# A change to a kernel

A Trainium2 kernel in raw Bass. Each change is traced through the code before it is run; then its result is given, and at the end why.

## The inputs

From the reference program:

~~~python
D_MODEL = 1024
BATCH = 1
SEQ = 512
DEPTH = 2
DEC_BATCH = 1
DEC_SEQ = 64
PAST_LEN = 512
CHUNK = 64
N_MIXERS = 2
N_SSD_LAYERS = (DEPTH + 1) // 2
N_CMLP_LAYERS = DEPTH // 2
SSD_D_INNER = 2 * D_MODEL
SSD_HEAD_DIM = 64
SSD_HEADS = SSD_D_INNER // SSD_HEAD_DIM
SSD_GROUPS = 8
SSD_STATE = 128
SSD_CONV = 4
SSD_CONV_DIM = SSD_D_INNER + 2 * SSD_GROUPS * SSD_STATE
SSD_IN_DIM = SSD_D_INNER + SSD_CONV_DIM + SSD_HEADS
CM_BLOCK = 128
CM_WIDTH = 2 * D_MODEL
CM_GROUPS = 8
FFN_HIDDEN = 4 * D_MODEL
DN_ALPHA = (2 * DEPTH) ** 0.25
DN_BETA = (8 * DEPTH) ** -0.25
LN_EPS = 1e-5
kernel_name = "hybrid_ssd_chunk_gmlp_streaming_step"
_drawn_inputs = setup_inputs
def setup_inputs(seed: int = 0) -> dict:
    key = jax.random.key(seed)
    ks = jax.random.split(key, 32)
    f32 = jnp.float32
    def nrm(k, shape, scale):
        return jax.random.normal(k, shape, f32) * scale
    nS, nC = N_SSD_LAYERS, N_CMLP_LAYERS
    dt0 = jnp.exp(jax.random.uniform(ks[8], (nS, SSD_HEADS), f32, np.log(1e-3), np.log(1e-1)))
    dt_bias = dt0 + jnp.log(-jnp.expm1(-dt0))
    return {
        "x_prompt": nrm(ks[0], (BATCH, SEQ, D_MODEL), 1.0),
        "x_sample": nrm(ks[1], (DEC_BATCH, DEC_SEQ, D_MODEL), 1.0),
        "state_ssm": nrm(ks[2], (nS, DEC_BATCH, SSD_HEADS, SSD_HEAD_DIM, SSD_STATE), 0.5),
        "state_conv": nrm(ks[3], (nS, DEC_BATCH, SSD_CONV - 1, SSD_CONV_DIM), 1.0),
        "ssd_w_in": nrm(ks[4], (nS, D_MODEL, SSD_IN_DIM), D_MODEL ** -0.5),
        "ssd_conv_w": nrm(ks[5], (nS, SSD_CONV, SSD_CONV_DIM), SSD_CONV ** -0.5),
        "ssd_conv_b": nrm(ks[6], (nS, SSD_CONV_DIM), 0.02),
        "ssd_dt_bias": dt_bias,
        "ssd_a_log": jnp.log(jax.random.uniform(ks[9], (nS, SSD_HEADS), f32, 1.0, 16.0)),
        "ssd_d": 1.0 + nrm(ks[10], (nS, SSD_HEADS), 0.1),
        "ssd_norm_w": 1.0 + nrm(ks[11], (nS, SSD_D_INNER), 0.02),
        "ssd_w_out": nrm(ks[12], (nS, SSD_D_INNER, D_MODEL), SSD_D_INNER ** -0.5 * DN_BETA),
        "cm_w_in": nrm(ks[13], (nC, D_MODEL, 2 * CM_WIDTH), D_MODEL ** -0.5),
        "cm_b_in": nrm(ks[14], (nC, 2 * CM_WIDTH), 0.02),
        "cm_ln_g": 1.0 + nrm(ks[15], (nC, CM_WIDTH), 0.02),
        "cm_ln_b": nrm(ks[16], (nC, CM_WIDTH), 0.02),
        "cm_w_s": nrm(ks[17], (nC, CM_GROUPS, CM_BLOCK, CM_BLOCK), CM_BLOCK ** -0.5),
        "cm_b_s": 1.0 + nrm(ks[18], (nC, CM_GROUPS, CM_BLOCK), 0.1),
        "cm_w_out": nrm(ks[19], (nC, CM_WIDTH, D_MODEL), CM_WIDTH ** -0.5 * DN_BETA),
        "ffn_w1": nrm(ks[20], (DEPTH, D_MODEL, FFN_HIDDEN), D_MODEL ** -0.5),
        "ffn_w2": nrm(ks[21], (DEPTH, FFN_HIDDEN, D_MODEL), FFN_HIDDEN ** -0.5 * DN_BETA),
        "ln1_g": 1.0 + nrm(ks[22], (DEPTH, D_MODEL), 0.02),
        "ln1_b": nrm(ks[23], (DEPTH, D_MODEL), 0.02),
        "ln2_g": 1.0 + nrm(ks[24], (DEPTH, D_MODEL), 0.02),
        "ln2_b": nrm(ks[25], (DEPTH, D_MODEL), 0.02),
    }
def setup_inputs(seed=0):
    import zlib
    import numpy as np
    out = dict(_drawn_inputs(seed))
    spreads = {}
    factors = {'ssd_norm_w': 7.215, 'cm_ln_g': 2.752, 'cm_ln_b': 2.901}
    for name, (base, spread) in spreads.items():
        noise = np.random.default_rng([zlib.crc32(name.encode()), seed]).standard_normal(out[name].shape)
        drawn = base * np.exp(spread * noise) if base else spread * noise
        out[name] = __import__('jax').numpy.asarray(drawn.astype(out[name].dtype))
    for name, factor in factors.items():
        out[name] = (out[name] * factor).astype(out[name].dtype)
    return out
~~~

## The kernel

This version passes the check below. Parts that the changes do not touch are left out, as marked.

~~~python
from contextlib import ExitStack
import concourse.bass as bass
from concourse import mybir
F32 = mybir.dt.float32
F32R = mybir.dt.float32r
ALU = mybir.AluOpType
ACT = mybir.ActivationFunctionType
P = 128
D = 1024
KT = D // P
TP, TS = 512, 64
T = TP + TS
HT = T // 2
TX = T + 2
UNIT = 1024
RING = 4
HALO = 3
RAW = HALO + TP + HALO + TS
CONV = RAW - HALO
GROUPS, HPG, HD, NST = 8, 4, 64, 128
HEADS = GROUPS * HPG
Q = 128
# ... lines 23 to 25 left out
BLK = 128
NTOK = 5
V_BANK = [0, 2, 1, 3, 4]
V2_AT = 16 * T - 4 * NTOK * P
CMW = 2048
U_SSD = 1
U_WOUT = U_SSD + 6 * GROUPS
U_FFN0 = U_WOUT + 16
U_V = U_FFN0 + 64
U_U = U_V + 16
U_CMOUT = U_U + 16
U_FFN1 = U_CMOUT + 16
UNITS = U_FFN1 + 64
PV_CONV = 0
PV_GRP = PV_CONV + GROUPS * 20
PV_BU = PV_GRP + GROUPS * 4
# ... lines 42 to 48 stand in the diff
ORDER = [0, 4, 1, 2, 3]
def cols(n):
    c = ORDER[n]
    return c * Q, (TS if c == 4 else Q)
def slot_turn(u):
    return (u if u < U_V else u - 16) // 2
FFN_BLOCKS = [("up", 0), ("up", 1), ("down", 0), ("up", 2), ("down", 1), ("up", 3), ("down", 2), ("down", 3)]
class Semaphores:
    def __init__(self, sem):
        self.tick_zero = sem("tick_zero")
        self.w_in0 = sem("w_in0")
        self.w_in1 = sem("w_in1")
# ... lines 61 to 65 left out
        self.slot_evac0 = sem("slot_evac0")
# ... lines 67 to 148 left out
        self.d_mean = sem("d_mean")
        self.d_var = sem("d_var")
        self.d_ln = sem("d_ln")
        self.d_rstd = sem("d_rstd")
        self.d_mr = sem("d_mr")
        self.gain_ready = sem("gain_ready")
        self.cd_ready = sem("cd_ready")
        self.t_ready = sem("t_ready")
        self.rl_ready = sem("rl_ready")
        self.rn_scaled = sem("rn_scaled")
        self.rn_centred = sem("rn_centred")
        self.rn_ready = sem("rn_ready")
# ... lines 161 to 168 stand in the diff
        self.v_done = sem("v_done")
        self.v_bias = sem("v_bias")
        self.v_gelu = sem("v_gelu")
        self.v_stat = sem("v_stat")
        self.v_mv = sem("v_mv")
# ... lines 174 to 183 stand in the diff
        self.s_bias = sem("s_bias")
        self.uv_ready = sem("uv_ready")
        self.uv_hi = sem("uv_hi")
        self.uv_lo = sem("uv_lo")
class Memory:
    def __init__(self, nc, ctx):
        base = (nc.sbuf_base + 63) // 64 * 64
        end = nc.sbuf_usable_end
        self.at = base
        def put(name, shape, dt=F32, offset=None):
            n = 4
            for s in shape[1:]:
                n *= s
            where = self.at if offset is None else (offset + 31) // 32 * 32
            assert where + n <= end, (name, where + n - end)
            if offset is None:
                self.at += (n + 31) // 32 * 32
            return nc.alloc_sbuf_tensor_at(name, shape, dt, offset=where)
        self.xh_ext = put("xh", [P, KT, TX], F32R)
        self.xl_ext = put("xl", [P, KT, TX], F32R)
        self.xh = self.xh_ext[:, :, 0:T]
        self.xl = self.xl_ext[:, :, 0:T]
        h0 = self.at
        self.hh = put("hh", [P, 16, T], F32R)
        l0 = self.at
        self.hl = put("hl", [P, 16, T], F32R)
# ... lines 210 to 213 left out
        self.pv = put("pv", [P, PV_N])
        self.ident = put("ident", [P, P])
        self.ones = put("ones", [P, P])
# ... lines 217 to 221 left out
        t0 = self.at
# ... lines 223 to 250 left out
        self.dec = put("dec", [P, 2, HPG, Q], offset=h0 + 14 * T * 4)
        self.yo = put("yo", [P, 2, 2, Q], offset=l0 + 14 * T * 4)
        self.xr = put("xr", [P, KT, T], offset=t0)
        self.dtt = put("dtt", [P, 8, T], offset=t0 + 2 * RAW * 4)
        row = T * 4
        self.r = put("r", [P, KT, T], offset=t0)
        self.rl = put("rl", [P, 2, T], offset=t0 + 8 * row)
        self.hq = put("hq", [P, 2, T], offset=t0 + 10 * row)
        self.s1 = put("s1", [P, 2, HT], offset=t0 + 12 * row)
        self.s2 = put("s2", [P, 2, HT], offset=t0 + 13 * row)
        self.msq = put("msq", [P, 2, HT], offset=t0 + 14 * row)
        self.rstd = put("rstd", [P, 2, HT], offset=t0 + 15 * row)
        self.mr = put("mr", [P, 2, HT], offset=t0 + 16 * row)
        self.na = put("na", [P, 4, HT], offset=t0 + 17 * row)
        self.xf = put("xf", [P, 4, HT], offset=t0 + 19 * row)
        self.sqm = put("sqm", [P, 2, T], offset=t0 + 21 * row)
        self.ta = put("ta", [P, 2, T], offset=t0 + 23 * row)
# ... lines 268 to 275 stand in the diff
        self.v2 = put("v2", [P, 2, 16 * T], offset=h0)
        self.bb = put("bb", [P, CMW], offset=l0)
# ... lines 278 to 284 stand in the diff
        self.bsb = put("bsb", [P, 8, BLK], offset=g0)
        g0 += 8 * BLK * 4
        self.ug = put("ug", [P, 2, T], offset=g0)
        g0 += 2 * row
        self.sb = put("sb", [P, 2, T], offset=g0)
        g0 += 2 * row
        self.vst = put("vst", [P, NTOK, 4, 6], offset=g0)
        g0 += NTOK * 4 * 6 * 4
        self.vmv = put("vmv", [P, NTOK, 2], offset=g0)
        g0 += 64
        self.vrs = put("vrs", [P, NTOK, 1], offset=g0)
        self.ps = ctx.enter_context(nc.psum_tensor("ps", [P, 8, 512], F32))
        self.acum_dram = nc.dram_tensor("acum_scratch", [HEADS, T], F32).ap()
        self.sem = S = Semaphores(lambda name: ctx.enter_context(nc.semaphore(name)))
        self.w_in = [S.w_in0, S.w_in1, S.w_in2, S.w_in3]
        self.slot_evac = [S.slot_evac0, S.slot_evac1]
        self.x_in = [S.x_in0, S.x_in1, S.x_in2, S.x_in3]
        self.vrow_out = [S.vrow_out0, S.vrow_out1]
def wait(engine, sem, value):
    if not isinstance(value, int) or value > 0:
        engine.wait_ge(sem, value)
def one(t, i):
    if isinstance(i, int):
        return t[:, i]
    v = t[:, bass.ds(i, 1)]
    if len(v.shape) == 3:
        return v.rearrange("p a t -> p (a t)")
    if len(v.shape) == 4:
        return v.rearrange("p a b t -> p (a b) t")
    return v.rearrange("p a b c t -> p (a b) c t")
# ... lines 315 to 340 left out
def pv_pair(m, n):
    at = PV_LN + 16 * n
    return m.pv[:, at:at + KT], m.pv[:, at + KT:at + 2 * KT]
def gain_bias_columns(m, n):
    at = PV_LN + 16 * n
    return m.pv[:, at:at + 2 * KT].rearrange("p (j k) -> p k j", j=2)
def gain_and_bias(m, n, k):
    at = PV_LN + 16 * n + k
# ... lines 349 to 359 left out
def repeat(ap, n):
    return ap.unsqueeze(1).to_broadcast([ap.shape[0], n, ap.shape[1]])
def sync_program(sp, m, A):
    S = m.sem
    sp.dma_start(m.wraw[:, 0], A["wstream"][0]).then_inc(m.w_in[0], 16)
    for n in range(4):
        sp.dma_start(m.xr[:, 2 * n:2 * n + 2], A["x"][:, 2 * n:2 * n + 2]).then_inc(m.x_in[n], 16)
        if n == 2:
            sp.dma_start(m.wraw[:, 1], A["wstream"][1]).then_inc(m.w_in[1], 16)
    for u in range(2, RING):
        sp.dma_start(m.wraw[:, u], A["wstream"][u]).then_inc(m.w_in[u], 16)
    def load(u, s):
        sp.wait_ge(S.gemm_done, u - 3)
        src = A["wstream"][u] if isinstance(u, int) else A["wstream"][bass.ds(u, 1)].rearrange("a p n -> p (a n)")
        sp.dma_start(m.wraw[:, s], src).then_inc(m.w_in[s], 16)
# ... lines 375 to 391 left out
    S = m.sem
# ... lines 393 to 459 left out
def tensor_program(pe, m, A):
    S = m.sem
    mm = pe.matmul
    def products(out, w, k, x, start, stop):
        w_hi, w_lo = m.wh[:, w, k * P:(k + 1) * P], m.wl[:, w, k * P:(k + 1) * P]
        mm(out, w_hi, x[0], start=start, stop=False)
        mm(out, w_hi, x[1], start=False, stop=False)
        return mm(out, w_lo, x[0], start=False, stop=stop)
    def unit(u, w, turn, xh, xl, each=None, half=half_of):
        s = w % 2
        pe.wait_ge(S.w_ready, u + 1)
        wait(pe, m.slot_evac[s], turn)
        steps = [(h, k) for h in range(2) for k in range(KT)] if each is None else \
            [(h, k) for k in range(KT) for h in range(2)]
        for h, k in steps:
            if each is not None and h == 0:
                each(k)
            x = half(xh, k, h), half(xl, k, h)
            last = products(m.ps[:, 2 * s + h, 0:x[0].shape[-1]], w, k, x, k == 0, k == KT - 1)
        last.then_inc(S.gemm_done, 1)
    def run_few(u0, n, xh, xl, half=half_of):
        for u in range(u0, u0 + n):
            unit(u, u % RING, slot_turn(u), xh, xl, half=half)
    def run(u0, n, xh, xl, half=half_of):
# ... lines 484 to 486 left out
    def deferred_sums(n):
        for h in range(2):
# ... lines 489 to 491 left out
            last = mm(m.ps[:, 6 + h, 0:HT], m.ones[:, :], m.s2[:, h], start=True, stop=True)
# ... lines 493 to 498 left out
    def last_block(n, u0, xh, xl):
        run_few(u0, 6, xh, xl)
        for h in range(2):
            for u in (u0 + 6, u0 + 7):
# ... lines 503 to 506 left out
                for k in range(KT):
                    if n % 2 and (h, u, k) == (1, u0 + 6, 6):
                        layer_norm_sums(n, 0)
                    last = products(m.ps[:, 2 * s + h, 0:HT], u % RING, k, (half_of(xh, k, h), half_of(xl, k, h)),
                                    k == 0, k == KT - 1)
                last.then_inc(S.gemm_done if h else S.half_done, 1)
    def first_unit(n, u):
        s = u % 2
        for h in range(2):
# ... lines 516 to 522 left out
            for k in range(KT):
                x = ext_half(m.xh_ext, k, h), ext_half(m.xl_ext, k, h)
                last = products(m.ps[:, 2 * s + h, 0:x[0].shape[-1]], u % RING, k, x, k == 0, k == KT - 1)
        last.then_inc(S.gemm_done, 1)
    unit(0, 0, 0, m.xh, m.xl, each=lambda k: pe.wait_ge(S.x_lo, k + 1))
# ... lines 528 to 530 left out
    for c in range(NCH):
        n = TS if c == 4 else Q
        last = pe.transpose(m.ps[0:n, 4 + c // 4, (c % 4) * P:(c % 4) * P + P],
# ... lines 534 to 536 left out
    def chunk_in(g, n):
        t0, q = cols(n)
# ... lines 539 to 547 left out
        for j, tile in enumerate((0, 2, 3)):
            last = pe.transpose(b[0:q, (j + 1) * P:(j + 2) * P], m.act[:, tile, t0:t0 + q], m.ident[:, :])
        last.then_inc(S.s1_done, 1)
    def chunk_out(g, n):
        t0, q = cols(n)
# ... lines 553 to 565 left out
        for j in range(2):
            for p in range(2):
                e = 2 * j + p
                last = mm(yb[p * HD:(p + 1) * HD, j * Q:j * Q + q], m.xdt[0:q, k, e * HD:(e + 1) * HD],
                          m.dec[0:q, k, e, 0:q], start=True, stop=True)
            if n > 0:
                last = mm(yb[:, (2 + j) * Q:(2 + j) * Q + q], h[:, j * P:(j + 1) * P], m.act[:, 1, t0:t0 + q],
                          start=True, stop=True)
        last.then_inc(S.s_done, 1)
    def mean_squares(g):
        pe.wait_ge(S.sq_sum, g + 1)
        for h in range(2):
            last = mm(m.ps[:, 6 + h, 0:HT], m.ones[:, :], m.y[:, 0, h * HT:(h + 1) * HT], start=True, stop=True)
        last.then_inc(S.ms_done, 1)
    def group(g, even, first=False, last=False):
# ... lines 581 to 606 left out
    group(0, True, first=True)
# ... lines 608 to 610 left out
    pe.wait_ge(S.yn_lo, GROUPS // 2)
    group(GROUPS - 1, False, last=True)
    run_few(U_WOUT + 6, 2, m.hh[:, 0:8], m.hl[:, 0:8])
    pe.wait_ge(S.yn_lo, GROUPS)
# ... lines 615 to 637 left out
        mm(out, x_hi, w_hi, start=(k == 0), stop=False)
        mm(out, x_hi, w_lo, start=False, stop=False)
        return mm(out, x_lo, w_hi, start=False, stop=(k == KT - 1))
    def v_first():
        layer_norm_sums(1, 1)
        for tiles_of in ((0, 1), (2, 3, 4)):
            h = 0 if tiles_of[0] == 0 else 1
            for k in range(KT):
                wait_x(pe, m, 1, h, k)
                pe.wait_ge(S.w_ready, U_V + k // 2 + 1)
                for t in tiles_of:
                    last = v_products(t, k // 2, k % 2)
                    if t == 4 and k % 2:
                        last.then_inc(S.gemm_done, 1)
                    elif t < 4 and k == KT - 1:
                        last.then_inc(S.v_done, 1)
    def v_block(b):
        for kp in range(4):
            pe.wait_ge(S.w_ready, 4 * b + (U_V + kp + 1))
            for t in range(NTOK):
                if kp == 0:
                    pe.wait_ge(S.v_gelu, 5 * b + (t - 4))
                for kk in range(2):
                    last = v_products(t, kp, kk)
                if kp == 3 and t < 4:
                    last.then_inc(S.v_done, 1)
            last.then_inc(S.gemm_done, 1)
# ... lines 665 to 681 stand in the diff
    last_block(2, U_CMOUT + 8, m.hh[:, 8:16], m.hl[:, 8:16])
    ffn(1, U_FFN1)
    layer_norm_sums(3, 1)
def scalar_program(act, m, A):
    S = m.sem
    f = act.activation
    act.dma_start(m.pv[:, :], A["pv"]).then_inc(S.pv_in, 16)
    act.dma_start(m.chalo[:, :, :, :], A["conv_halo"]).then_inc(S.chalo_in, 16)
    act.wait_ge(m.w_in[0], 16)
    f(m.wh[:, 0], m.wraw[:, 0], ACT.Copy).then_inc(S.w_hi, 1)
    for k in range(KT):
        act.wait_ge(m.x_in[k // 2], 16)
        f(m.xh[:, k], m.xr[:, k], ACT.Copy).then_inc(S.x_hi, 1)
    act.wait_ge(S.pv_in, 16)
    f(m.nega[:, :], m.pv[:, PV_ALOG:PV_ALOG + 1], ACT.Exp).then_inc(S.dt_act, 1)
    act.wait_ge(m.slot_evac[0], 1)
# ... lines 698 to 702 left out
    def raw_tile(g, j, u):
# ... lines 704 to 706 left out
        wait(act, S.conv_tap, 16 * g + 4 * (j - 1))
# ... lines 708 to 712 left out
        f(r[:, 2 * HALO + TP:RAW], m.ps[:, 2 * s + 1, TP - HT:HT], ACT.Copy).then_inc(m.slot_evac[s], 1)
    def silu_z(g, j, u):
        s = (U_SSD + 4 + j) % 2
        act.wait_ge(S.gemm_done, u + 1)
        wait(act, S.gate_ready, g)
        f(halves(m.zs[:, j]), bank_pair(m, s), ACT.Silu).then_inc(m.slot_evac[s], 1)
    def silu_conv(g):
        wait(act, S.h_ready, 5 * g)
        for b in range(2):
            act.wait_ge(S.conv_tap, 16 * g + (8 * b + 8))
            f(m.act[:, 2 * b:2 * b + 2, 0:TP], m.acc[:, 2 * b:2 * b + 2, 0:TP], ACT.Silu).then_inc(S.silu_ready, 1)
            f(m.act[:, 2 * b:2 * b + 2, TP:T], m.acc[:, 2 * b:2 * b + 2, TP + HALO:CONV],
              ACT.Silu).then_inc(S.silu_ready, 1)
    def load_group(g):
        rows = A["acum"][4 * g:4 * g + 4] if isinstance(g, int) else A["acum"][bass.ds(4 * g, 4)]
        wait(act, S.dec_arg, 5 * g)
        act.dma_start(m.acb[:, :, :], rows.unsqueeze(0).to_broadcast([P, HPG, T])).then_inc(S.acb_in, 16)
        wait(act, S.h_ready, 5 * g - 3)
        src = A["ssm_in"][:, bass.ds(HPG * HD * g, HPG * HD)] if not isinstance(g, int) else \
            A["ssm_in"][:, HPG * HD * g:HPG * HD * (g + 1)]
        act.dma_start(m.hs[:, :], src).then_inc(S.hs_in, 16)
    def exp_acum(g):
        act.wait_ge(S.acb_in, 16 * g + 16)
        wait(act, S.h_ready, 5 * g)
        for p in range(2):
            at = slice(p * HD, (p + 1) * HD)
            f(m.eab[at, :, :], m.acb[at, :, :].rearrange("p (j e) t -> p e j t", e=2)[:, p], ACT.Exp)
        f(m.elast[:, :, 0:4], m.acb[:, :, 0:TP].rearrange("p h (c q) -> p h c q", q=Q)[:, :, :, Q - 1], ACT.Exp)
        f(m.elast[:, :, 4], m.acb[:, :, T - 1], ACT.Exp).then_inc(S.ea_ready, 1)
# ... lines 742 to 748 left out
    def rms(g):
        act.wait_ge(S.ms_done, g + 1)
        wait(act, S.yn_f, 2 * g)
        f(halves(m.rms[:, :]), m.ps[:, 6:8, 0:HT], ACT.Ln, bias=m.eps[:, :], scale=1.0 / (HPG * HD)).then_inc(S.ms_ln, 1)
        act.wait_ge(S.ms_ln, g + 1)
        f(m.rms[:, :], m.rms[:, :], ACT.Exp, scale=-0.5).then_inc(S.rms_ready, 1)
    def round_y(g):
        at = slice(2 * g, 2 * g + 2) if isinstance(g, int) else bass.ds(2 * g, 2)
        act.wait_ge(S.yn_f, 2 * g + 2)
        f(m.hh[:, at], m.gy[:, :, :], ACT.Copy).then_inc(S.yn_hi, 1)
# ... lines 759 to 763 left out
    act.dma_start(A["acum"], m.dtt[32:64, DT_OUT, :]).then_inc(S.acum_out, 16)
# ... lines 765 to 772 left out
    def group(g, more, first=False):
# ... lines 774 to 804 left out
    group(0, True, first=True)
# ... lines 806 to 812 left out
    def square(n, idx):
        wait(act, S.sum2_ready, 10 * n + (idx - 1))
        j = idx % 2
        out, src = (m.sqm[:, j], m.r[:, idx]) if idx < 6 else \
            (half_of(m.sqm, j, 0), half_of(m.r, idx, 0))
        f(out, src, ACT.Square).then_inc(S.sqr_ready, 1)
    def layer_norm_deferred(n, u0):
        d = n // 2
        gain, bias = pv_pair(m, n)
        act.wait_ge(S.res_ready, 8 * (d + 1))
        f(m.xh_ext[:, :, T:TX], gain_bias_columns(m, n), ACT.Copy).then_inc(S.ext_hi, 1)
        def round_scaled(k, h=None):
            cut = (lambda t: t[:, k]) if h is None else (lambda t: half_of(t, k, h))
# ... lines 826 to 845 left out
    def layer_norm(n, u0, between=None):
# ... lines 847 to 853 left out
        def square_b7():
            u = u0 + 7
            act.wait_ge(m.slot_evac[u % 2], slot_turn(u) + 1)
            f(half_of(m.sqm, 1, 1), half_of(m.r, 7, 1), ACT.Square).then_inc(S.sqr_ready, 1)
        def mean_squared(h):
            act.wait_ge(S.stat_done, 2 * (n // 2) + h + 1)
            f(m.msq[:, h], m.ps[:, 4 + h, 0:HT], ACT.Square, scale=1.0 / D).then_inc(S.msq_ready, 1)
        def log_variance(h):
            act.wait_ge(S.var_ready, 4 * (n // 2) + 2 * h + 2)
            f(m.msq[:, h], m.msq[:, h], ACT.Ln, bias=m.eps[:, :]).then_inc(S.var_ln, 1)
# ... lines 864 to 866 left out
        def tile(h, k):
# ... lines 868 to 870 left out
            gain, bias = gain_and_bias(m, n, k)
            na = m.na[:, k % 4]
            if n == 3:
                f(half_of(m.r, k, h), na, ACT.Identity, bias=bias, scale=gain).then_inc(S.nrm_x, 1)
                return
            last = f(half_of(m.xh, k, h), na, ACT.Identity, bias=bias, scale=gain)
            if affine_by_act(n, h, k):
                wait_xf_slot(act, m, n, h, k)
                last = f(m.xf[:, k % 4], na, ACT.Identity, bias=bias, scale=gain)
            last.then_inc(S.nrm_x, 1)
# ... lines 881 to 910 left out
    def ffn(layer, u0):
        for b, (kind, c) in enumerate(FFN_BLOCKS):
            if kind == "up":
                with act.Fori(0, 4) as i:
                    for j in range(2):
# ... lines 916 to 918 left out
                        f(m.cd[:, j], m.ps[:, 2 * (u % 2) + 1, HT:HT + 2], ACT.Copy).then_inc(S.cd_ready, 1)
                        act.wait_ge(S.t_ready, 2 * i + (before + 1))
                        f(m.rl[:, j], m.ta[:, j], ACT.Relu, bias=m.cd[:, j, 1:2], scale=-1.0).then_inc(S.rl_ready, 1)
# ... lines 922 to 925 left out
                        f(one(m.hh, 2 * i + (8 * (c % 2) + j)), m.rl[:, j], ACT.Square).then_inc(S.hid_hi, 1)
                        if c < 2 and j == 1:
                            k = i + 4 * c
                            act.wait_ge(S.gain_ready, layer + 1)
                            act.wait_ge(S.rn_centred, i + (8 * layer + 4 * c + 1))
                            f(one(m.r, k), one(m.r, k), ACT.Identity, bias=m.again[:, layer, bass.ds(i + (KT + 4 * c), 1)],
                              scale=m.again[:, layer, bass.ds(k, 1)]).then_inc(S.rn_ready, 1)
    act.wait_ge(S.tail_out, 16)
    layer_norm_deferred(0, U_WOUT + 8)
    ffn(0, U_FFN0)
    def load_v_bias():
        act.wait_ge(S.gemm_done, U_V)
        act.dma_start(m.bb[:, :], A["bias_v"].to_broadcast([P, CMW])).then_inc(S.bb_in, 16)
# ... lines 939 to 946 stand in the diff
    act.wait_ge(S.v_zero, 4)
    for part, place in ((0, "v1"), (1, "v2")):
        with act.Fori(0, 2) as i:
            for t in range(NTOK):
                n = TS if t == 4 else P
                act.wait_ge(S.v_bias, 5 * i + (10 * part + t + 1))
                if part == 0:
                    dst = m.v1[0:n, bass.ds(4 * i, 4), t, :]
                else:
                    dst = m.v2[0:n, bass.ds(i, 1), V2_AT:].rearrange(
                        "p a (m t c) -> p (a m) t c", t=NTOK, c=P)[:, :, t, :]
                f(dst, m.ps[0:n, V_BANK[t], :].rearrange("p (m c) -> p m c", c=P), ACT.Gelu_apprx_tanh).then_inc(S.v_gelu, 1)
    act.wait_ge(S.v_mv, NTOK)
# ... lines 960 to 981 stand in the diff
def vector_program(dve, m, A):
    S = m.sem
    tt, ts, stt, cp = dve.tensor_tensor, dve.tensor_scalar, dve.scalar_tensor_tensor, dve.tensor_copy
    dve.wait_ge(S.w_hi, 1)
    tt(m.wl[:, 0], m.wraw[:, 0], m.wh[:, 0], ALU.subtract).then_inc(S.w_ready, 1)
    for k in range(KT):
        dve.wait_ge(S.x_hi, k + 1)
        tt(m.xl[:, k], m.xr[:, k], m.xh[:, k], ALU.subtract).then_inc(S.x_lo, 1)
    dve.wait_ge(S.x_lo, KT)
    dve.memset(m.raw[:, :, 0:HALO], 0.0).then_inc(S.raw_zero, 1)
    d = m.dtt
    dve.wait_ge(S.pv_in, 16)
    dve.wait_ge(S.dt_act, 1)
    ts(m.nega[:, :], m.nega[:, :], -1.0, None, ALU.mult).then_inc(S.dt_dve, 1)
    dve.wait_ge(S.gemm_done, 1)
    ts(halves(d[:, 0]), bank_pair(m, 0), m.pv[:, PV_DTB:PV_DTB + 1], None, ALU.add).then_inc(m.slot_evac[0], 1)
    dve.wait_ge(S.dt_act, 3)
    ts(d[:, 3], d[:, 2], 1.0, None, ALU.add).then_inc(S.dt_dve, 1)
    dve.wait_ge(S.dt_dve, 2)
    ts(d[:, 5], d[:, 3], 1.0, None, ALU.subtract).then_inc(S.dt_dve, 1)
    dve.reciprocal(d[:, 6], d[:, 3]).then_inc(S.dt_dve, 1)
    dve.wait_ge(S.dt_dve, 4)
    tt(d[:, 5], d[:, 2], d[:, 5], ALU.subtract).then_inc(S.dt_dve, 1)
    dve.wait_ge(S.dt_dve, 5)
    tt(d[:, 5], d[:, 5], d[:, 6], ALU.mult).then_inc(S.dt_dve, 1)
    dve.wait_ge(S.dt_dve, 6)
    dve.wait_ge(S.dt_act, 4)
    stt(d[:, 1], d[:, 0], 0.0, d[:, 5], ALU.max, ALU.add).then_inc(S.dt_dve, 1)
    dve.wait_ge(S.dt_dve, 7)
    tt(d[:, 1], d[:, 1], d[:, 4], ALU.add).then_inc(S.dt_dve, 1)
    dve.wait_ge(S.dt_dve, 8)
    ts(d[:, 2], d[:, 1], m.nega[:, :], None, ALU.mult).then_inc(S.dt_dve, 1)
    dve.wait_ge(S.dt_dve, 9)
    dve.wait_ge(S.consts, 6)
    for c in range(NCH):
        q = TS if c == 4 else Q
        dve.tensor_tensor_scan(d[:, DT_OUT, c * Q:c * Q + q], m.ones[:, 0:q], d[:, 2, c * Q:c * Q + q],
                               0.0, ALU.mult, ALU.add).then_inc(S.dt_dve, 1)
    dve.wait_ge(S.dt_dve, DT_ACUM)
    cp(d[0:32, DT_OUT, :], d[0:32, 1, :]).then_inc(S.dt_dve, 1)
    def conv_params(g):
        a = 20 * g + PV_CONV
        src = m.pv[:, a:a + 20] if isinstance(g, int) else m.pv[:, bass.ds(a, 20)]
        wait(dve, S.conv_tap, 16 * g)
        cp(m.cpar[:, :, :].rearrange("p a b -> p (a b)"), src).then_inc(S.cpar_ready, 1)
    def conv(g, j):
# ... lines 1028 to 1031 left out
        dve.wait_ge(m.slot_evac[s], 3 * g + (turn + 1))
        dve.wait_ge(S.cpar_ready, g + 1)
        for b, at in enumerate((TP, RAW - HALO)):
            dst = m.ctail[:, g, j, b] if isinstance(g, int) else \
                m.ctail[:, bass.ds(g, 1), j, b].rearrange("p a c -> p (a c)")
            cp(dst, r[:, at:at + HALO]).then_inc(S.ctail_ready, 1)
        if j == 0:
            wait(dve, S.silu_ready, 4 * g)
            dve.wait_ge(S.raw_zero, 1)
        ts(a, r[:, 0:CONV], m.cpar[:, j, 0:1], m.cpar[:, j, 4:5], ALU.mult, ALU.add).then_inc(S.conv_tap, 1)
        for k in range(1, 4):
            dve.wait_ge(S.conv_tap, 16 * g + (4 * j + k))
            stt(a, r[:, k:k + CONV], m.cpar[:, j, k:k + 1], a, ALU.mult, ALU.add).then_inc(S.conv_tap, 1)
    def group_columns(g):
        dve.wait_ge(S.tokd_ready, 2)
        for dst, at in ((m.gdt, 0), (m.gac, HEADS)):
            src = m.tokd[:, :, at + 4 * g:at + 4 * g + 4] if isinstance(g, int) else \
                m.tokd[:, :, bass.ds(4 * g + at, 4)]
            wait(dve, S.m_ready, 5 * g)
            cp(dst[:, :, :], src).then_inc(S.gdt_ready, 1)
        dve.wait_ge(S.gdt_ready, 2 * g + 2)
        dve.wait_ge(S.acb_in, 16 * g + 16)
        last = m.acb[:, :, 0:TP].rearrange("p h (c q) -> p c h q", q=Q)[:, :, :, Q - 1]
        tt(m.win[:, 0:4, :], last, m.gac[:, 0:4, :], ALU.subtract).then_inc(S.win_arg, 1)
        tt(m.win[:, 4, :], m.acb[:, :, T - 1], m.gac[:, 4, :], ALU.subtract).then_inc(S.win_arg, 1)
    def window(g):
        dve.wait_ge(S.win_exp, g + 1)
        tt(m.dtw[:, :, :], m.gdt[:, :, :], m.win[:, :, :], ALU.mult).then_inc(S.dtw_ready, 1)
    def skip_params(g):
        a = 4 * g + PV_GRP
        wait(dve, S.y_skip, 5 * g)
        cp(m.skip[:, :], m.pv[:, a:a + 2] if isinstance(g, int) else m.pv[:, bass.ds(a, 2)]).then_inc(S.skip_ready, 1)
    def norm_params(g):
        a = 4 * g + (PV_GRP + 2)
        wait(dve, S.yn_f, 2 * g)
        cp(m.normw[:, :], m.pv[:, a:a + 2] if isinstance(g, int) else m.pv[:, bass.ds(a, 2)]).then_inc(S.normw_ready, 1)
# ... lines 1068 to 1079 left out
    def before(g, n):
        t0, q = cols(n)
# ... lines 1082 to 1088 left out
        for e in range(HPG):
            last = ts(m.dec[0:q, k, e, 0:q], m.acb[0:q, e, t0:t0 + q], m.gac[0:q, ORDER[n], e:e + 1], 0.0,
                      ALU.subtract, ALU.min)
        last.then_inc(S.dec_arg, 1)
    def operands(g, n):
        t0, q = cols(n)
# ... lines 1095 to 1110 left out
    def after(g, n):
        t0, q = cols(n)
# ... lines 1113 to 1131 left out
        for j in range(2):
            last = stt(m.y[:, j, t0:t0 + q], m.act[:, 2 + j, t0:t0 + q], m.skip[:, j:j + 1], yb[:, j * Q:j * Q + q],
# ... lines 1134 to 1161 left out
    def split(g):
        at = slice(2 * g, 2 * g + 2) if isinstance(g, int) else bass.ds(2 * g, 2)
# ... lines 1164 to 1175 left out
    def group(g, more, first=False):
# ... lines 1177 to 1220 left out
    group(0, True, first=True)
# ... lines 1222 to 1250 left out
    def scaled_lo(n, turn, k, h=None):
        cut = (lambda t: t[:, k]) if h is None else (lambda t: half_of(t, k, h))
# ... lines 1253 to 1255 left out
    def layer_norm(n, u0):
        deferred = n % 2 == 0
        if deferred:
            at = PV_LN + 16 * n
# ... lines 1260 to 1304 left out
        def affine(h, k):
# ... lines 1306 to 1308 left out
            gain, bias = gain_and_bias(m, n, k)
# ... lines 1310 to 1366 left out
    def normalized(layer, u, c, i, j):
# ... lines 1368 to 1372 left out
        stt(halves(ta), m.mean[:, :, :], m.cd[:, j, 0:1], bank_pair(m, u % 2), ALU.mult, ALU.subtract
            ).then_inc(m.slot_evac[u % 2], 1)
        dve.wait_ge(m.slot_evac[u % 2], i + (slot_turn(u) + 1))
        tt(halves(ta), halves(ta), m.rstd[:, :, :], ALU.mult).then_inc(S.t_ready, 1)
    def residual_tile(layer, c, i):
        r = halves(one(m.r, i + 4 * c))
        turn = 8 * layer + 4 * c + 1
        tt(r, r, m.rstd[:, :, :], ALU.mult).then_inc(S.rn_scaled, 1)
        dve.wait_ge(S.d_mr, layer + 1)
        dve.wait_ge(S.rn_scaled, i + turn)
        tt(r, r, m.mr[:, :, :], ALU.subtract).then_inc(S.rn_centred, 1)
    def hidden_lo(layer, c, i, j):
# ... lines 1385 to 1388 left out
        tt(one(m.hl, k), m.hq[:, j], one(m.hh, k), ALU.subtract).then_inc(S.hid_lo, 1)
# ... lines 1390 to 1414 left out
    dve.memset(m.v1[TS:P, :, 4, :], 0.0).then_inc(S.v_zero, 1)
    dve.wait_ge(S.gemm_done, U_V)
    v2 = m.v2[TS:P, :, V2_AT:].rearrange("p a (m t c) -> p a m t c", t=NTOK, c=P)
    for a in range(2):
        dve.memset(v2[:, a, :, 4, :], 0.0).then_inc(S.v_zero, 1)
    dve.memset(m.vmv[:, :, :], 0.0).then_inc(S.v_zero, 1)
    dve.wait_ge(S.bb_in, 16)
    def v_bias(b, t):
# ... lines 1423 to 1427 left out
        bank = m.ps[0:n, V_BANK[t], :]
        row = m.bb[0:n, bass.ds(512 * b, 512)] if not isinstance(b, int) else m.bb[0:n, 512 * b:512 * (b + 1)]
        tt(bank, bank, row, ALU.add).then_inc(S.v_bias, 1)
    for part in range(2):
        with dve.Fori(0, 2) as i:
            for t in range(NTOK):
                v_bias(i + 2 * part, t)
                if t > 0:
                    v_stats(dve, m, part, i, t - 1)
            v_stats(dve, m, part, i, NTOK - 1)
    dve.wait_ge(S.v_stat, 20)
    dve.wait_ge(S.v_zero, 4)
    for t in range(NTOK):
        n = TS if t == 4 else P
# ... lines 1442 to 1492 stand in the diff
    layer_norm(2, U_CMOUT + 8)
    ffn(1, U_FFN1)
def v_stats(dve, m, part, i, t):
    S = m.sem
    n = TS if t == 4 else P
    dve.wait_ge(S.v_gelu, 5 * i + (10 * part + t + 1))
    if part == 0:
        src = m.v1[0:n, bass.ds(4 * i, 4), t, :]
    else:
        src = m.v2[0:n, bass.ds(i, 1), V2_AT:].rearrange(
            "p a (m t c) -> p (a m) t c", t=NTOK, c=P)[:, :, t, :]
    dst = m.vst[0:n, t, bass.ds(i + 2 * part, 1), :].rearrange("p a b -> p (a b)")
    dve.bn_stats(dst, src).then_inc(S.v_stat, 1)
def encoder_program(nc, A):
    with ExitStack() as ctx:
        m = Memory(nc, ctx)
        A = dict(A, acum=m.acum_dram)
# ... lines 1510 to 1528 left out
def tiles(v):
    return v.reshape(v.shape[:-1] + (-1, P)).transpose((len(v.shape),) + tuple(range(len(v.shape))))
def kernel(x_prompt, x_sample, state_ssm, state_conv, ssd_w_in, ssd_conv_w, ssd_conv_b, ssd_dt_bias, ssd_a_log, ssd_d,
# ... lines 1532 to 1550 left out
    v = cm_w_in[0][:, CMW:]
    parts.append(v.reshape(4, 2, P, 4, 512).transpose(3, 0, 2, 1, 4).reshape(16, P, UNIT))
    parts.append(stream_units(cm_w_in[0][:, :CMW]))
    parts.append(stream_units(cm_w_out[0]))
    parts += ffn(1)
    wstream = f(np.concatenate(parts))
    conv = np.concatenate([ssd_conv_w[0], ssd_conv_b], axis=0)
    by_tile = tiles(conv).transpose(0, 2, 1)
    conv_g = np.stack([by_tile[:, [16 + g, 24 + g, 2 * g, 2 * g + 1]] for g in range(GROUPS)], axis=1)
    skip = tiles(np.repeat(ssd_d[0], HD))
    grp = np.concatenate([skip.reshape(P, GROUPS, 2), tiles(ssd_norm_w[0]).reshape(P, GROUPS, 2)], axis=2)
    lns = np.stack([np.concatenate([tiles(a[i]), tiles(q[i])], axis=1)
# ... lines 1563 to 1569 stand in the diff
    xt = np.concatenate([x_prompt[0], x_sample[0]], axis=0)
    arrays = {
        "wstream": wstream,
        "x": f(xt.T.reshape(KT, P, T).transpose(1, 0, 2)),
        "pv": pv,
# ... lines 1575 to 1588 stand in the diff
    A.update({n: nc.dram_tensor("out_" + n, s, F32, kind="ExternalOutput").ap() for n, s in outs.items()})
    encoder_program(nc, A)
    got = run_bass_kernel_spmd(nc, [arrays], core_ids=[0]).results[0]
    y = got["out_y"].transpose(1, 0, 2).reshape(D, T).T
    tail = got["out_conv_tail"]
    rows = tail.transpose(3, 4, 1, 2, 0)
    xs = rows[:, :, :, 2:4].reshape(2, HALO, di)
    bs = rows[:, :, :, 0].reshape(2, HALO, -1)
    cs = rows[:, :, :, 1].reshape(2, HALO, -1)
# ... lines 1598 to 1601 stand in the diff
~~~

## The check

Each version is built for the chip and then run in the instruction-level simulator with its race detector on. The run must end, and the outputs must be finite and agree with the reference within bounds. A version can fail by a data race, a semaphore race, a deadlock, NaN or inf, wrong values, a read of memory that it has not written, or a refusal by the build. The simulator fills memory that was never written with NaN and refuses most reads of bytes that still belong to an earlier tile.

## Change 1, to the kernel above

~~~diff
--- before.py
+++ after.py
@@ -42,7 +42,9 @@
 PV_LN = PV_BU + 16
 PV_DTB = PV_LN + 4 * 16
 PV_ALOG = PV_DTB + 1
-PV_N = PV_ALOG + 1
+PV_CMG = PV_ALOG + 1
+PV_CMB = PV_CMG + 16
+PV_N = PV_CMB + 16
 DT_OUT = 7
 DT_ACUM = 14
 DT_STEPS = 15
@@ -161,8 +163,6 @@
         self.x_lo_pool = sem("x_lo_pool")
         self.y_out = sem("y_out")
         self.bb_in = sem("bb_in")
-        self.gam_in = sem("gam_in")
-        self.bet_in = sem("bet_in")
         self.ws_in = sem("ws_in")
         self.bs_in = sem("bs_in")
         self.ws_masked = sem("ws_masked")
@@ -174,10 +174,11 @@
         self.v_ln = sem("v_ln")
         self.v_rs = sem("v_rs")
         self.v_zero = sem("v_zero")
-        self.wsm_ready = sem("wsm_ready")
-        self.vm_n = sem("vm_n")
-        self.vm_g = sem("vm_g")
+        self.wsum_done = sem("wsum_done")
+        self.wsum_ready = sem("wsum_ready")
         self.vm_ready = sem("vm_ready")
+        self.sbias_ready = sem("sbias_ready")
+        self.vrow_ready = sem("vrow_ready")
         self.vrow_out0 = sem("vrow_out0")
         self.vrow_out1 = sem("vrow_out1")
         self.mix_done = sem("mix_done")
@@ -268,8 +269,8 @@
         self.mean = put("mean", [P, 2, HT], offset=t0 + 25 * row)
         self.again = put("again", [P, 2, 2 * KT], offset=t0 + 26 * row)
         self.cd = put("cd", [P, 2, 2], offset=t0 + 26 * row + 128)
-        self.gam = put("gam", [P, CMW], offset=t0)
-        self.bet = put("bet", [P, CMW], offset=t0 + CMW * 4)
+        self.wsb = put("wsb", [P, 8, BLK], offset=t0)
+        self.sbias = put("sbias", [P, 2, BLK], offset=t0 + 2 * row)
         g0 = t0 + 8 * row
         vrow = NTOK * P * 4
         self.v1 = put("v1", [P, 8, NTOK, P], offset=g0)
@@ -278,7 +279,7 @@
         g0 += 8 * vrow
         self.vm = put("vm", [P, 2, NTOK, P], offset=g0)
         g0 += 2 * vrow
-        self.wsm = put("wsm", [P, BLK], offset=g0)
+        self.vrow = put("vrow", [P, 2, TS], offset=g0)
         g0 += BLK * 4
         self.wst = put("wst", [P, 8, BLK], offset=g0)
         g0 += 8 * BLK * 4
@@ -665,17 +666,26 @@
     v_first()
     with pe.Fori(1, 4) as b:
         v_block(b)
+    def spatial(k, j, ws):
+        pe.wait_ge(S.vm_ready, k + 1)
+        for t in range(4):
+            mm(m.ps[:, 4 + 2 * j, t * BLK:(t + 1) * BLK], m.vm[:, j, t, :], ws, start=True, stop=True)
+        mm(m.ps[:, 5 + 2 * j, 0:TS], m.vm[0:TS, j, 4, :], ws[0:TS, 0:TS], start=True, stop=True)
+        mm(m.ps[:, 5 + 2 * j, TS:2 * TS], m.vm[0:TS, j, 4, :], m.ident[0:TS, 0:TS],
+           start=True, stop=True).then_inc(S.mix_done, 1)
     pe.wait_ge(S.v_gelu, 5 * 3 + 4)
-    with pe.Fori(0, 4) as i:
-        for n in range(4):
-            u, j = U_U + n, n % 2
-            unit(4 * i + u, u % RING, 2 * i + slot_turn(u), m.xh, m.xl)
-            pe.wait_ge(S.wsm_ready, 2 * i + (n // 2 + 1))
-            pe.wait_ge(S.vm_ready, 4 * i + (n + 1))
-            for t in range(4):
-                mm(m.ps[:, 4 + 2 * j, t * BLK:(t + 1) * BLK], m.vm[:, j, t, :], m.wsm[:, :], start=True, stop=True)
-            mm(m.ps[:, 5 + 2 * j, 0:TS], m.vm[0:TS, j, 4, :], m.wsm[0:TS, 0:TS],
-               start=True, stop=True).then_inc(S.mix_done, 1)
+    run_few(U_U, 1, m.xh, m.xl)
+    pe.wait_ge(S.ws_masked, 1)
+    for b in range(2):
+        last = mm(m.ps[:, 6 + b, :].rearrange("p (g t) -> p g t", t=BLK), m.ones[:, :], m.wst[:, 4 * b:4 * b + 4, :],
+                  start=True, stop=True)
+    last.then_inc(S.wsum_done, 1)
+    for k in range(16):
+        if k < 15:
+            run_few(U_U + k + 1, 1, m.xh, m.xl)
+        if k == 1:
+            pe.wait_ge(S.wsum_ready, 1)
+        spatial(k, k % 2, m.wst[:, k // 2, :])
     pe.wait_ge(S.uv_lo, 8)
     run(U_CMOUT, 2, m.hh[:, 0:8], m.hl[:, 0:8])
     pe.wait_ge(S.uv_lo, 16)
@@ -939,8 +949,6 @@
     layer_norm(1, U_V - 8, load_v_bias)
     wait_x(act, m, 1, 1, 6)
     wait_x(act, m, 1, 1, 7)
-    act.dma_start(m.gam[:, :], A["ln_gain"].to_broadcast([P, CMW])).then_inc(S.gam_in, 16)
-    act.dma_start(m.bet[:, :], A["ln_bias"].to_broadcast([P, CMW])).then_inc(S.bet_in, 16)
     act.dma_start(m.wst[:, :, :], A["w_spatial"]).then_inc(S.ws_in, 16)
     act.dma_start(m.bsb[:, :, :], A["b_spatial"].to_broadcast([P, 8 * BLK]).rearrange("p (g t) -> p g t", g=8)
                   ).then_inc(S.bs_in, 16)
@@ -960,22 +968,30 @@
     f(m.vrs[:, :, :], m.vmv[:, :, 1:2], ACT.Ln, bias=m.eps[:, :]).then_inc(S.v_ln, 1)
     act.wait_ge(S.v_ln, 1)
     f(m.vrs[:, :, :], m.vrs[:, :, :], ACT.Exp, scale=-0.5).then_inc(S.v_rs, 1)
-    def u_tile(i, j):
+    def u_gelu(i, j):
         u = U_U + j
-        act.wait_ge(S.vm_ready, 2 * i + (j + 1))
-        act.dma_start(A["v_rows"][:, bass.ds(2 * i + j, 1)].rearrange("p a c -> p (a c)") if not isinstance(i, int)
-                      else A["v_rows"][:, 2 * i + j], m.vm[0:TS, j, 4, :]).then_inc(m.vrow_out[j], 16)
         act.wait_ge(S.gemm_done, 2 * i + (u + 1))
         wait(act, S.uv_ready, 2 * i + (j - 1))
-        bias = m.pv[:, bass.ds(2 * i + (PV_BU + j), 1)] if not isinstance(i, int) else m.pv[:, PV_BU + j:PV_BU + j + 1]
+        bias = m.pv[:, bass.ds(2 * i + (PV_BU + j), 1)] if not isinstance(i, int) else \
+            m.pv[:, PV_BU + 2 * i + j:PV_BU + 2 * i + j + 1]
         f(halves(m.ug[:, j]), bank_pair(m, u % 2), ACT.Gelu_apprx_tanh, bias=bias).then_inc(m.slot_evac[u % 2], 1)
+    def uv_round(i, j):
         act.wait_ge(S.uv_ready, 2 * i + (j + 1))
         f(one(m.hh, 2 * i + j), m.sb[:, j], ACT.Copy).then_inc(S.uv_hi, 1)
-    u_tile(0, 0)
-    u_tile(0, 1)
-    with act.Fori(1, 8) as i:
-        u_tile(i, 0)
-        u_tile(i, 1)
+        act.wait_ge(S.vrow_ready, 2 * i + (j + 1))
+        act.dma_start(A["v_rows"][:, bass.ds(2 * i + j, 1)].rearrange("p a c -> p (a c)") if not isinstance(i, int)
+                      else A["v_rows"][:, 2 * i + j], m.vrow[:, j]).then_inc(m.vrow_out[j], 16)
+    u_gelu(0, 0)
+    act.wait_ge(S.wsum_done, 1)
+    f(m.wsb[:, :, :].rearrange("p (b g) t -> p b (g t)", b=2), m.ps[:, 6:8, :], ACT.Copy).then_inc(S.wsum_ready, 1)
+    u_gelu(0, 1)
+    with act.Fori(0, 7) as i:
+        uv_round(i, 0)
+        u_gelu(i + 1, 0)
+        uv_round(i, 1)
+        u_gelu(i + 1, 1)
+    uv_round(7, 0)
+    uv_round(7, 1)
     layer_norm_deferred(2, U_CMOUT + 8)
     ffn(1, U_FFN1)
     layer_norm(3, UNITS - 8)
@@ -1442,51 +1458,46 @@
         dve.bn_aggr(m.vmv[0:n, t, :], m.vst[0:n, t, :, :].rearrange("p a b -> p (a b)")).then_inc(S.v_mv, 1)
     dve.wait_ge(S.v_rs, 1)
     dve.wait_ge(S.v_mv, NTOK)
-    dve.wait_ge(S.gam_in, 16)
-    dve.wait_ge(S.bet_in, 16)
+    v2_tiles = [m.v2[:, a, V2_AT:].rearrange("p (m t c) -> p m t c", t=NTOK, c=P) for a in range(2)]
+    def norm_v(k):
+        j = k % 2
+        v, kv = (m.v1, k) if k < 8 else (v2_tiles[(k - 8) // 4], k % 4)
+        for t in range(NTOK):
+            o = ts(m.vm[:, j, t, :], v[:, kv, t, :], m.vmv[:, t, 0:1], m.vrs[:, t, 0:1], ALU.subtract, ALU.mult)
+        o.then_inc(S.vm_ready, 1)
+    def spatial_bias(k):
+        stt(m.sbias[:, k % 2], m.wsb[:, k // 2], m.pv[:, PV_CMB + k:PV_CMB + k + 1], m.bsb[:, k // 2], ALU.mult, ALU.add
+            ).then_inc(S.sbias_ready, 1)
+    def mix(k):
+        j, u = k % 2, U_U + k
+        gain, bias = m.pv[:, PV_CMG + k:PV_CMG + k + 1], m.pv[:, PV_CMB + k:PV_CMB + k + 1]
+        row = m.sbias[:, j]
+        dve.wait_ge(S.mix_done, k + 1)
+        dve.wait_ge(S.sbias_ready, k + 1)
+        stt(m.sb[:, j, 0:TP].rearrange("p (n t) -> p n t", t=BLK),
+            m.ps[:, 4 + 2 * j, :].rearrange("p (n t) -> p n t", t=BLK), gain, repeat(row, 4), ALU.mult, ALU.add
+            ).then_inc(S.s_bias, 1)
+        stt(m.sb[:, j, TP:T], m.ps[:, 5 + 2 * j, 0:TS], gain, row[:, 0:TS], ALU.mult, ALU.add).then_inc(S.s_bias, 1)
+        wait(dve, m.vrow_out[j], 16 * (k // 2))
+        ts(m.vrow[:, j], m.ps[:, 5 + 2 * j, TS:2 * TS], gain, bias, ALU.mult, ALU.add).then_inc(S.vrow_ready, 1)
+        dve.wait_ge(S.s_bias, 2 * k + 2)
+        dve.wait_ge(m.slot_evac[u % 2], slot_turn(u) + 1)
+        tt(m.sb[:, j], m.sb[:, j], m.ug[:, j], ALU.mult).then_inc(S.uv_ready, 1)
+    def uv_low(k):
+        dve.wait_ge(S.uv_hi, k + 1)
+        tt(m.hl[:, k], m.sb[:, k % 2], m.hh[:, k], ALU.subtract).then_inc(S.uv_lo, 1)
+    norm_v(0)
+    norm_v(1)
     dve.wait_ge(S.bs_in, 16)
-    v2_tiles = [m.v2[:, a, V2_AT:].rearrange("p (m t c) -> p m t c", t=NTOK, c=P) for a in range(2)]
-    def norm_v(k, v, kv, j):
-        if not isinstance(k, int):
-            dve.wait_ge(m.vrow_out[j], 8 * (k - j))
-        for t in range(NTOK):
-            src = v[:, kv, t, :] if isinstance(kv, int) else v[:, bass.ds(kv, 1), t, :].rearrange("p a c -> p (a c)")
-            o = ts(m.vm[:, j, t, :], src, m.vmv[:, t, 0:1], m.vrs[:, t, 0:1], ALU.subtract, ALU.mult)
-        o.then_inc(S.vm_n, 1)
-        cut = (lambda x: x[:, k * P:(k + 1) * P]) if isinstance(k, int) else (lambda x: x[:, bass.ds(P * k, P)])
-        dve.wait_ge(S.vm_n, k + 1)
-        tt(m.vm[:, j], m.vm[:, j], repeat(cut(m.gam), NTOK), ALU.mult).then_inc(S.vm_g, 1)
-        dve.wait_ge(S.vm_g, k + 1)
-        tt(m.vm[:, j], m.vm[:, j], repeat(cut(m.bet), NTOK), ALU.add).then_inc(S.vm_ready, 1)
-    def spatial_weights(g):
-        cp(m.wsm[:, :], m.wst[:, g, :] if isinstance(g, int) else m.wst[:, bass.ds(g, 1), :].rearrange("p a c -> p (a c)")
-           ).then_inc(S.wsm_ready, 1)
-    def mix(i, j):
-        row = m.bsb[:, bass.ds(i, 1), :].rearrange("p a c -> p (a c)") if not isinstance(i, int) else m.bsb[:, i, :]
-        u = U_U + j
-        dve.wait_ge(S.mix_done, 2 * i + (j + 1))
-        tt(m.sb[:, j, 0:TP].rearrange("p (n t) -> p n t", t=BLK),
-           m.ps[:, 4 + 2 * j, :].rearrange("p (n t) -> p n t", t=BLK), repeat(row, 4), ALU.add).then_inc(S.s_bias, 1)
-        tt(m.sb[:, j, TP:T], m.ps[:, 5 + 2 * j, 0:TS], row[:, 0:TS], ALU.add).then_inc(S.s_bias, 1)
-        dve.wait_ge(S.s_bias, 4 * i + (2 * j + 2))
-        dve.wait_ge(m.slot_evac[u % 2], i + (slot_turn(u) + 1))
-        tt(m.sb[:, j], m.sb[:, j], m.ug[:, j], ALU.mult).then_inc(S.uv_ready, 1)
-        dve.wait_ge(S.uv_hi, 2 * i + (j + 1))
-        k = 2 * i + j
-        tt(one(m.hl, k), m.sb[:, j], one(m.hh, k), ALU.subtract).then_inc(S.uv_lo, 1)
-    dve.wait_ge(S.ws_masked, 1)
-    spatial_weights(0)
-    norm_v(0, m.v1, 0, 0)
-    norm_v(1, m.v1, 1, 1)
-    for first, last, v, at in ((0, 3, m.v1, 2), (3, 5, v2_tiles[0], -6), (5, 7, v2_tiles[1], -10)):
-        with dve.Fori(first, last) as i:
-            mix(i, 0)
-            norm_v(2 * i + 2, v, 2 * i + at, 0)
-            mix(i, 1)
-            spatial_weights(i + 1)
-            norm_v(2 * i + 3, v, 2 * i + (at + 1), 1)
-    mix(7, 0)
-    mix(7, 1)
+    dve.wait_ge(S.wsum_ready, 1)
+    spatial_bias(0)
+    spatial_bias(1)
+    for k in range(16):
+        mix(k)
+        if k < 14:
+            norm_v(k + 2)
+            spatial_bias(k + 2)
+        uv_low(k)
     block(U_CMOUT, "first")
     for j in range(2):
         dve.wait_ge(m.vrow_out[j], 16 * 8)
@@ -1563,7 +1574,8 @@
                     for i in range(2) for a, q in ((ln1_g, ln1_b), (ln2_g, ln2_b))], axis=1)
     pv = f(np.concatenate([
         conv_g.reshape(P, -1), grp.reshape(P, -1), tiles(cm_b_in[0, :CMW]), lns.reshape(P, -1),
-        np.concatenate([ssd_dt_bias[0]] * 4)[:, None], np.concatenate([ssd_a_log[0]] * 4)[:, None]], axis=1))
+        np.concatenate([ssd_dt_bias[0]] * 4)[:, None], np.concatenate([ssd_a_log[0]] * 4)[:, None],
+        tiles(cm_ln_g[0]), tiles(cm_ln_b[0])], axis=1))
     assert pv.shape == (P, PV_N)
     halo = tiles(state_conv[0, 0]).transpose(0, 2, 1)
     halo = np.stack([halo[:, [16 + g, 24 + g, 2 * g, 2 * g + 1]] for g in range(GROUPS)], axis=1)
@@ -1575,14 +1587,12 @@
         "conv_halo": f(halo),
         "ssm_in": f(state_ssm[0, 0].transpose(2, 0, 1).reshape(NST, HEADS * HD)),
         "bias_v": f(cm_b_in[:, CMW:]),
-        "ln_gain": f(cm_ln_g),
-        "ln_bias": f(cm_ln_b),
         "w_spatial": f(cm_w_s[0].transpose(2, 0, 1)),
         "b_spatial": f(cm_b_s[0].reshape(1, -1)),
     }
     outs = {
         "y": (P, KT, T), "ssm_p": (NST, HEADS * HD), "ssm_s": (NST, HEADS * HD),
-        "conv_tail": (P, GROUPS, 4, 2, HALO), "v_rows": (TS, 16, P),
+        "conv_tail": (P, GROUPS, 4, 2, HALO), "v_rows": (P, 16, TS),
     }
     nc = bacc.Bacc("TRN2", target_bir_lowering=False, num_devices=1)
     A = {n: nc.dram_tensor(n, a.shape, mybir.dt.from_np(a.dtype), kind="ExternalInput").ap() for n, a in arrays.items()}
@@ -1598,4 +1608,4 @@
     new_rows = np.concatenate([xs, bs, cs], axis=2)
     ssm = [got[n].reshape(NST, HEADS, HD).transpose(1, 2, 0)[None, None] for n in ("out_ssm_p", "out_ssm_s")]
     return (f(y[None, :TP]), f(y[None, TP:]), f(ssm[0]), f(new_rows[0][None, None]), f(ssm[1]), f(new_rows[1][None, None]),
-            f(got["out_v_rows"].reshape(1, 1, TS, CMW)))
+            f(got["out_v_rows"].transpose(2, 1, 0).reshape(1, 1, TS, CMW)))
~~~

### Trace

1. The diff, in order.
 - `PV_N` grows by 32 columns (`PV_CMG`, `PV_CMB`): 128 bytes per partition.
 - Semaphores: `gam_in`, `bet_in`, `wsm_ready`, `vm_n`, `vm_g` leave; `wsum_done`, `wsum_ready`, `sbias_ready`, `vrow_ready` arrive.
 - Memory: `gam`/`bet` become `wsb` (t0) and `sbias` (t0+2 rows); `wsm` becomes `vrow` in its 512 bytes.
 - PE: U units unrolled with unit k+1 ahead of `spatial(k)`; a column-sum matmul into banks 6 and 7; an identity product into bank 5+2j.
 - ACT: two DMAs dropped; `u_tile` split into `u_gelu` and `uv_round`; a copy to `wsb`.
 - DVE: gain and bias moved behind the matmul; loop unrolled.
 - Host: pv columns, `v_rows` stored as (P,16,TS) and transposed back.

2. Arithmetic. Old: sum over s of (vn·g+b)·w, plus bs. New: `stt(... gain, repeat(row, 4), ALU.mult, ALU.add)` with row = wsb·b+bs. wsb must be the sum over s of w[s,t]. `w_spatial` is [s,g,t], so an all-ones stationary operand gives that sum on every partition. Are the ones equal to 1? `scale=1.0 / D` on sums made with them says so. For the 64-token piece the sum needs s<64 only, while wsb sums 128 rows; that agrees if the masking leaves zeros for s>t. The masking lines are left out, but `ws_masked` and the block-causal use fit it. Channel tile k uses group k//2: 256 channels per group, two tiles. `tiles(cm_ln_g[0])` is [128,16], column k being tile k. Consistent.

3. v_rows. `m.vm[0:TS, j, 4, :]` against `m.ident[0:TS, 0:TS]` gives [channel, token]; `ts(... gain, bias, ALU.mult, ALU.add)` restores the affine; `transpose(2, 1, 0)` gives (64,16,128), reshaped to 2048 channels. Shapes of the DMA are [128,64] on both sides.

4. PSUM legality. In bank 5+2j two matmuls with `start=True` follow each other on disjoint columns. Does the second destroy the first? The Trainium skill's PSUM page says the start flag clears written-bits over the bank, not data, and nothing accumulates afterwards. The sums use 4×128=512 fp32, one bank. Each stt or ts takes one PSUM tensor at most.

5. Banks 6 and 7. The sums land there before `spatial(1)`, which uses 6 and 7. PE at k=1: `pe.wait_ge(S.wsum_ready, 1)`, raised by ACT's copy of `m.ps[:, 6:8, :]`. `spatial(0)` uses 4 and 5 only, so ACT's read meets no PE write. Bank 4 held V token tile 4, and PE waits only `v_gelu` 19; but `vm_ready` 1 follows `v_rs`, which follows `v_mv` and `v_stat` 20, so bank 4 was evacuated.

6. Bank reuse at k and k+2. `spatial(2)` needs `vm_ready` 3, raised by `norm_v(2)`, which DVE issues after `mix(0)`. The two sums are read before `wait_ge(S.s_bias, 2 * k + 2)`. The vrow read is not covered by that wait. Can PE overwrite bank 5 during it? After it come the uv multiply and five `ts` of `norm_v` on the same engine; the skill states that VectorE is strict FIFO and that a next op starts only when the pipe empties unless overlapped, so the fifth op's increment comes after that read. Ordered.

7. Unit slots. U_U = 145, odd. slot_turn(145)=64: odd units 1..127 are 64 evacuations. slot_turn(146)=65: even units 0..128 are 65. At k=15, u=160, turn 72. `mix(k)` waits slot_turn+1: 65 for k=0. PE's turn, `slot_turn(u)` of the unrolled unit, is equal to the former `2 * i + slot_turn(u)`. Banks 0–3 are freed by `v_gelu` 19.

8. Deadlock? First trips: PE unit 0, sums (ws_masked, where the old PE also needed it, through `wsm_ready` after unit 0), unit 1, spatial 0, unit 2 (needs u_gelu 0), spatial 1, unit 3 (needs u_gelu 1), spatial 2 (needs `norm_v(2)` after mix 0). ACT: u_gelu 0, wsb copy, u_gelu 1, uv_round 0 (uv_ready 1, vrow_ready 1), u_gelu 2. DVE: mix 0, norm 2, uv_low 0 (uv_hi 1). Middle, k=8: unit 9 needs u_gelu 7, which follows uv_round 5, which needs mix 5 and spatial 5, already issued. Last: uv_round 14 and 15 follow u_gelu 15; k=15 has no unit. Before `wsum_ready` DVE has issued norm 0 and 1, which is all PE needs. No cycle.

9. Reuse of SBUF. `vm[j]`: `norm_v(k+2)` follows mix k's `mix_done` k+1; no DMA reads vm now, so the removed vrow wait on it is not needed. `vrow[j]`: `wait(dve, m.vrow_out[j], 16 * (k // 2))`; k=2 waits 16, k=15 waits 112, exactly the prior DMAs, one in flight per semaphore. `ug[j]`: u_gelu k waits uv_ready k-1, so multiply k-2 is finished. `sb[j]`: ACT reads it before uv_hi k+1, which uv_low k awaits before mix k+2. `sbias`: written for k+2 after mix k read it, read behind `sbias_ready`.

10. v2 lies over hh and hl: V2_AT=6656, tile 8 at 6656–7296, tile 12 likewise in hl. hh[11] starts at 6336 and is written after mix 11; tile 11 was read after mix 9. hl[11] is written by uv_low 11; tile 12 was read in trip 10. hl[13] spans 7488–8064 and tile 14 was read in trip 12; hl[14] reaches 8640 in tile 15, read in trip 13. All reads first.

11. Overlays. wsb takes 4096 bytes at t0, sbias starts at 4608 and ends at 5632, below 8 rows = 18432, inside the former gam/bet. ACT writes wsb after the same `wait_x` lines that preceded the gam DMA. wst is now read by PE to k=15, bytes 44544–48640 from t0, touching `sqm` at 48384; ACT's squares need residuals of later units, and PE runs matmuls in order. The vrow DMAs are awaited at 16·8 after `block(U_CMOUT, "first")`, as the vm ones were.

12. Left over: SBUF grows 128 bytes; the total cannot be formed because several `put` lines are left out. Semaphores fall by one. `pv` is behind `pv_in` on ACT and DVE. `wst` is behind `ws_masked` on PE, `bsb` behind `bs_in`. The `Fori(0, 7)` indices give k=2..15 for u_gelu and 0..13 for uv_round, then 14 and 15.

13. Weighing: no fault followed to an end. The riskiest new access is DVE's vrow read of bank 5+2j against `spatial(k+2)`, closed by `pe.wait_ge(S.vm_ready, k + 1)` behind DVE order. Remaining doubt lies in the unprinted space total and masking. The forecast is a pass.

Verdict before the run: it passes the check (chance of passing: 86 in 100).

### Result

The version passed the check. It also gave the right result on a Trainium2 chip.

## Why change 1 passed

A near version failed with a data race:

~~~text
RaceCondition: Single-core race (core 0)
WRITE(r_96) without proper synchronization with prior op READ(vrow_113) that updates vrow_out0 to 128, but this WRITE only waited on vrow_out0 >= 112. The prior op is SDMA packets on HWDGE queue of Activation (qActDynamicHW) engines 0,1,2,3,4,5,6,7,8,9,10,11,12,13,14,15 (#53 on engine 0).
Prior Instruction I-1496 : ACT DMACopy wait:S[vrow_ready]>=15 out=[dt.float32@out_v_rows_set+896:[[1024, 128], [1, 64]]] in=[dt.float32@vrow_113_set:[[128, 128], [1, 64]]] queue=qActDynamicHW mode=Copy oob_is_err=True cce_op=AluOpType.bypass single_packet=False ant_dge_precooked=True  update:S[vrow_out0]+=16
[cut]
~~~

From that version to this one:

~~~diff
--- before.py
+++ after.py
@@ -272,5 +272,4 @@
         self.wsb = put("wsb", [P, 8, BLK], offset=t0)
         self.sbias = put("sbias", [P, 2, BLK], offset=t0 + 2 * row)
-        self.vrow = put("vrow", [P, 2, TS], offset=t0 + 3 * row)
         g0 = t0 + 8 * row
         vrow = NTOK * P * 4
@@ -281,4 +280,6 @@
         self.vm = put("vm", [P, 2, NTOK, P], offset=g0)
         g0 += 2 * vrow
+        self.vrow = put("vrow", [P, 2, TS], offset=g0)
+        g0 += BLK * 4
         self.wst = put("wst", [P, 8, BLK], offset=g0)
         g0 += 8 * BLK * 4
~~~

The riskiest point is where the row buffer `vrow` lives while its last output DMAs run. DVE waits for them with `dve.wait_ge(m.vrow_out[j], 16 * 8)`, but only after `block(U_CMOUT, "first")`. Anything that block writes must therefore not share bytes with `vrow`.

`r` fills bytes 0 to 18432 from `t0`. This version puts `vrow` after `vm`, at 18432 + 20480 + 5120 = 44032 to 44544, inside `xf` and outside `r`.

In the near version `offset=t0 + 3 * row` put it at 6912 to 7424, inside `r[:, 3]` (6912 to 9216). The message names `WRITE(r_96)` against ACT's DMA. Its offset 896 = 14·64 and `vrow_ready` 15 make it tile 14, which raises `vrow_out0` to 128. The writer had waited only for 112, which is `16 * (k // 2)` in `mix(14)`. The write is likely the block's residual; its lines are left out.

The deciding rule is in the message and the Trainium skill's DMA page: a DMA has finished only when its full semaphore count has arrived. `wsb` and `sbias` do lie inside `r`, but DVE reads them before it runs the block, and its wait for `s_bias` 32 in `mix(15)` comes behind the last of those reads.

The trace in hindsight. The forecast was right, but the trace only partly closed the risk the near run exposes. Step 11 recorded that the `vrow` DMAs "are awaited at 16·8 after `block(U_CMOUT, "first")`", without asking what that block writes or computing that `vrow` (44032 to 44544) lies outside `r` (0 to 18432). Step 9's count is right: tile 15 waits 112, the seven earlier DMAs on `vrow_out1`; the near race was with the eighth on `vrow_out0`.

Step 2's zero mask rests on left-out lines, and step 11's late squares on left-out residual lines. The pass settles the space doubt and, for these inputs, the masked sums. Step 13's chosen access, the read of bank 5+2j, is not the one that broke nearby.

To carry over. When a buffer that an output DMA reads is placed in memory shared with later tensors, find the wait for the last DMA and check that nothing written before it shares the buffer's bytes.
